# A change to a kernel

A Trainium2 kernel in Tile for eight cores. Each change is traced through the code before it is run; then its result is given, and at the end why.

## The inputs

From the reference program:

~~~python
D_MODEL = 1024
BATCH = 1
SEQ = 512
DEPTH = 2
RET_HEADS = 4
RET_QK_DIM = D_MODEL // RET_HEADS
RET_V_DIM = 2 * RET_QK_DIM
RET_QK_W = RET_HEADS * RET_QK_DIM
RET_V_W = RET_HEADS * RET_V_DIM
RET_CHUNK = 128
ROPE_BASE = 10000.0
SB_HEADS = 16
SB_DIM = 64
SB_W = SB_HEADS * SB_DIM
SB_BLOCK = 128
D_FF = 4 * D_MODEL
N_MOD = 6
EPS = 1e-6
GN_EPS = 1e-5
IN_SPLITS = (RET_QK_W, RET_QK_W, RET_V_W, RET_V_W, SB_W, SB_W, SB_W, D_MODEL, D_MODEL)
IN_W = sum(IN_SPLITS)
kernel_name = "hybrid_retention_stickbreaking_gated_block"
_drawn_inputs = setup_float32
def setup_float32(seed: int = 0) -> dict:
    key = jax.random.key(0)
    ks = jax.random.split(key, 16)
    f32 = jnp.float32
    def w(k, shape, fan_in):
        return jax.random.normal(k, shape, f32) * (fan_in ** -0.5)
    def gain(k, shape):
        return 1.0 + 0.02 * jax.random.normal(k, shape, f32)
    return {
        "x": jax.random.normal(ks[0], (BATCH, SEQ, D_MODEL), f32),
        "c": jax.random.normal(ks[1], (BATCH, D_MODEL), f32),
        "norm_mix_g": gain(ks[2], (DEPTH, D_MODEL)),
        "w_in": w(ks[3], (DEPTH, D_MODEL, IN_W), D_MODEL),
        "w_ret_out": w(ks[4], (DEPTH, RET_V_W, D_MODEL), RET_V_W),
        "w_sb_out": w(ks[5], (DEPTH, SB_W, D_MODEL), SB_W),
        "w_mix_out": w(ks[6], (DEPTH, D_MODEL, D_MODEL), D_MODEL),
        "norm_mlp_g": gain(ks[7], (DEPTH, D_MODEL)),
        "w_up": w(ks[8], (DEPTH, D_MODEL, D_FF), D_MODEL),
        "w_down": w(ks[9], (DEPTH, D_FF, D_MODEL), D_FF),
        "w_ada": w(ks[10], (DEPTH, D_MODEL, N_MOD * D_MODEL), D_MODEL),
        "b_ada": 0.02 * jax.random.normal(ks[11], (DEPTH, N_MOD * D_MODEL), f32),
        "final_g": gain(ks[12], (D_MODEL,)),
    }
def setup_float32(seed=0):
    import zlib
    import numpy as np
    out = dict(_drawn_inputs(seed))
    spreads = {}
    factors = {'norm_mix_g': 3.283, 'norm_mlp_g': 2.876, 'final_g': 2.878}
    for name, (base, spread) in spreads.items():
        noise = np.random.default_rng([zlib.crc32(name.encode()), seed]).standard_normal(out[name].shape)
        drawn = base * np.exp(spread * noise) if base else spread * noise
        out[name] = __import__('jax').numpy.asarray(drawn.astype(out[name].dtype))
    for name, factor in factors.items():
        out[name] = (out[name] * factor).astype(out[name].dtype)
    return out
def setup_inputs():
    return {k: jnp.asarray(v).astype(jnp.bfloat16) for k, v in setup_float32(0).items()}
~~~

## The kernel

This version passes the check below. Parts that the changes do not touch are left out, as marked.

~~~python
import contextlib
import ml_dtypes
import numpy as np
import concourse.bass as bass
from concourse import mybir
BF = mybir.dt.bfloat16
F32 = mybir.dt.float32
F16 = mybir.dt.float16
AF = mybir.ActivationFunctionType
OP = mybir.AluOpType
G8 = [list(range(8))]
CHIP = ("core_a", "core_b", "hbm")
D, T, L = 1024, 512, 2
HT = 256
EPS, GN_EPS = 1e-6, 1e-5
# ... lines 16 to 25 left out
def _consts():
    i = np.arange(128)
    ident = np.eye(128)
    negtri = np.where(i[:, None] >= i[None, :], -1.0, 0.0)
    negones = -np.ones((128, 128))
# ... lines 31 to 36 left out
    dec = []
# ... lines 38 to 44 left out
def kernel(tc, ins, outs):
# ... lines 46 to 48 left out
    with es:
        es.enter_context(nc.allow_low_precision(reason="bf16 matmul operands"))
        wp = es.enter_context(tc.sbuf_pool(name="wp", bufs=1))
        sb = es.enter_context(tc.sbuf_pool(name="sb", bufs=1))
        ps = es.enter_context(tc.psum_pool(name="ps", bufs=1))
# ... lines 54 to 56 left out
        rope_d = nc.inline_tensor(rope_d, name="rope_tab")
        dec_d = nc.inline_tensor(dec_d, name="dec_tab")
        pid = nc.sync.partition_id()
        vpid = nc.vector.partition_id()
        MM = nc.tensor.matmul
# ... lines 62 to 69 stand in the diff
        class Block:
            def __init__(self, outs, stream="M"):
                self.cm = tc.collective(replica_groups=G8, shared_outs=[o[:] for o in outs], sems=len(outs), stream=stream)
                self.cc = self.cm.__enter__()
                self.i = 0
            def send(self, out_ap, in_ap, **kw):
                s = self.cc.sems[self.i]
                self.i += 1
                inc = self.cc.remote_dma_broadcast_einops(out_ap, in_ap, remote_sem=s, **kw)
                self.cc.wait_inc(s, inc, acquire=[out_ap])
            def close(self):
                self.cm.__exit__(None, None, None)
        AGP = dict(repeat="R p f -> S p R f")
        dma = nc.sync.dma_start
        chain = []
        W = [dict(), dict()]
        ada = [[], []]
        def bulk(out, in_, depth=2):
            i = dma(out=out, in_=in_)
            if len(chain) >= depth:
                tc.add_manual_dep(i.ins, chain[-depth].ins.name, mybir.DependencyInfo(mybir.DependencyClass.Sync, mybir.DependencyReason.DATA), reason="bulk depth")
            chain.append(i)
        def load_ada(l, i, depth=2):
            a = S("ada", [128, 2048], bufs=3, name=f"ada{l}{i}")
            for j in range(2):
                bulk(a[:, j * 1024 : (j + 1) * 1024], ins["w_ada"][l, :, i * 2048 + j * 1024 : i * 2048 + (j + 1) * 1024], depth)
            ada[l].append(a)
        def load_win(l, parts, depth=2):
# ... lines 98 to 100 left out
            lay = {
# ... lines 102 to 107 left out
            for nm in parts:
                tot = sum(n for n, _ in lay[nm])
                w[nm] = wp.tile([128, 8, tot], BF, name=f"w{nm}{l}", tag=f"w{nm}")
# ... lines 111 to 115 left out
        def load_rest(l, parts, depth=2):
            w = W[l]
            for nm in parts:
                if nm == "ret":
                    w["ret"] = wp.tile([128, 8, 2, 128], BF, name=f"wret{l}", tag="wret")
                    for k in range(0, 8, 4):
                        bulk(w["ret"][:, k : k + 4], ins["w_ret_out"][l].rearrange("(r p j) n -> p r j n", p=128, j=2)[:, k : k + 4], depth)
                    continue
                nk, n, src = {"sbo": (8, 128, "w_sb_out"), "mix": (8, 128, "w_mix_out"), "up": (8, 512, "w_up"), "dn": (4, 1024, "w_down")}[nm]
                w[nm] = wp.tile([128, nk, n], BF, name=f"w{nm}{l}", tag=f"w{nm}")
                step = max(1, 1024 // n)
                v = ins[src][l].rearrange("(k p) n -> p k n", p=128)
                for k in range(0, nk, step):
                    bulk(w[nm][:, k : k + step], v[:, k : k + step], depth)
# ... lines 130 to 138 stand in the diff
        bt = S("bt", [128, 128])
        dma(out=bt[0:96, :], in_=ins["b_ada"].rearrange("l (j p) -> (l j) p", p=128))
        dma(out=bt[96:112, :], in_=ins["norm_mix_g"].rearrange("l (j p) -> (l j) p", p=128))
        dma(out=bt[112:128, :], in_=ins["norm_mlp_g"].rearrange("l (j p) -> (l j) p", p=128))
# ... lines 143 to 148 stand in the diff
        load_win(0, ("vg",), 4)
# ... lines 150 to 160 stand in the diff
            return t
        one8, epsx, epsg, one1 = const("one8", 1.0, (8, 128)), const("epsx", EPS), const("epsg", GN_EPS), const("one1", 1.0)
        nc.scalar.preload_act_table_set("natural_log_exp_and_others")
        def sigmoid(out_ap, in_ap, n):
            view = (lambda t: t) if len(in_ap.shape) == 2 else (lambda t: t.rearrange("p (a b) -> p a b", a=2))
# ... lines 166 to 172 stand in the diff
        sigmoid(csg[:], cc1[:], 1)
        cact = S("cact", [128, 1])
        V.tensor_tensor(cact[:], cc1[:], csg[:], op=OP.mult)
        own = [S(f"own{l}", [128, 6], F32) for l in range(L)]
        scs = [S(f"scs{l}", [128, 2], F32) for l in range(L)]
        gnf = S("gnf", [128, 5], F32)
        badaT = S("badaT", [128, 136], F32)
        def mod_part(l, lo, hi):
            n = (hi - lo) * 8
            pm = P("t", f"pm{l}{lo}")
            for i in range(n):
                j = lo * 8 + i
                MM(pm[:, i : i + 1], lhsT=ada[l][j // 16][:, (j % 16) * 128 : (j % 16 + 1) * 128], rhs=cact[:], start=True, stop=True)
            part = S(f"modp{l}{lo}", [128, n], F32)
            V.tensor_copy(part[:], pm[:, 0:n])
            allp = S(f"moda{l}{lo}", [128, 8, n], F32, name=f"moda{l}{lo}")
            bl = Block([allp], "C")
            bl.send(allp[:], part[:], **AGP)
            bl.close()
            return allp
        def mod_full(l, lo, hi, allp):
            n = (hi - lo) * 8
            md = S(f"mod{l}{lo}", [128, n], F32)
            V.reduce_sum(md[:], allp[:].rearrange("p r f -> p f r"), axis=mybir.AxisListType.X)
            V.tensor_add(md[:], md[:], badaT[:, l * 48 + lo * 8 : l * 48 + hi * 8])
            o = own[l]
            V.tensor_copy(o[:, lo:hi], md[:].rearrange("p (m d) -> p m d", d=8)[:, :, bass.ds(vpid, 1)].rearrange("p m a -> p (m a)"))
            if lo == 0:
                V.scalar_tensor_tensor(scs[l][:, 0:1], o[:, 1:2], 1.0, gnf[:, l : l + 1], op0=OP.add, op1=OP.mult)
            if hi == 6:
# ... lines 203 to 241 stand in the diff
                p = P("t", f"pxo{hf}", [128, HT], BF)
                for i in range(2):
                    nc.tensor.transpose(p[:, i * 128 : (i + 1) * 128], xo[:, hf * 2 + i, :], ident)
# ... lines 245 to 268 stand in the diff
            ACT(ln[:], pms[:], AF.Ln, bias=epsx[:], scale=1.0 / D)
            rs = S(f"rs{hf}", [128, 1, HT])
            ACT(rs[:, 0, :], ln[:], AF.Exp, scale=-0.5)
            Hn = S(f"H{hf}", [128, 8, HT], name=f"Hn{hf}")
            for k in range(0, 8, 2):
                V.tensor_tensor(X[:, k : k + 2, :], X[:, k : k + 2, :], rs[:].to_broadcast([128, 2, HT]), op=OP.mult)
                for kk in (k, k + 1):
                    V.tensor_scalar(Hn[:, kk, :], X[:, kk, :], md[:, c0 + kk : c0 + kk + 1], None, op0=OP.add)
            return Hn
# ... lines 278 to 291 stand in the diff
            rot = S(f"rot{hf}", [128, 2, 2, HT], name=f"rot{l}{hf}")
            V.tensor_tensor(m[:, 0], qr[:, :, 0, :], cs, op=OP.mult)
            V.tensor_tensor(m[:, 1], qr[:, :, 1, :], sn, op=OP.mult)
            V.tensor_tensor(rot[:, :, 0, :], m[:, 0], m[:, 1], op=OP.subtract)
            V.tensor_tensor(m[:, 2], qr[:, :, 0, :], sn, op=OP.mult)
# ... lines 297 to 315 stand in the diff
                    for i in range(2):
                        MM(p[:, o : o + n], lhsT=q[:, 1, i, j * 128 : (j + 1) * 128], rhs=q[:, 0, i, t0:256], start=(i == 0), stop=(i == 1))
# ... lines 318 to 339 stand in the diff
                    cols = [0, 256, 512] if i == 0 else [128, 384, 640, 768]
                for j, c in enumerate(cols):
                    MM(p[:, i, :], lhsT=Sc[:, c : c + 128], rhs=st["vg", j // 2][:, j % 2, 0:256], start=(j == 0), stop=(j == tt))
            bst = S(f"bst{hf}", [128, 2, 6], F32)
            for i in range(2):
# ... lines 345 to 351 stand in the diff
            mv = S(f"mv{hf}", [128, 2, 2], F32)
            for i in range(2):
                V.bn_aggr(mv[:, i, :], bsp[:, i].rearrange("p a b -> p (a b)"))
            rg = S(f"rg{hf}", [128, 2], F32)
            ACT(rg[:], mv[:, :, 1], AF.Ln, bias=epsg[:])
            ACT(rg[:], rg[:], AF.Exp, scale=-0.5)
            gt = S(f"gt{hf}", [128, 2, 256])
# ... lines 359 to 364 stand in the diff
                    nc.tensor.transpose(pt[:, j, i, :], gt[:, i, :].rearrange("p (e j) -> p j e", j=2)[:, j, :], ident)
            gT = S(f"gT{hf}", [128, 512])
            V.tensor_copy(gT[:], pt[:].rearrange("p j i t -> p (j i t)"))
            bl.send(G[:], gT[:], **AGP)
        def sb_proj(l, hf):
            w = W[l]
            p = P("a", f"psq{l}{hf}")
            for i in range(2):
                for k in range(8):
                    MM(p[:, i * HT : (i + 1) * HT], lhsT=w["sqk"][:, k, i * 128 : (i + 1) * 128], rhs=H[hf][:, k, :], start=(k == 0), stop=(k == 7))
            sq = S(f"sqT{hf}", [128, HT], name=f"sqT{l}{hf}")
            V.tensor_scalar(sq[:], p[:, 0:HT], 0.125 / 64.0, None, op0=OP.mult)
            sk = S(f"skT{hf}", [128, HT], name=f"skT{l}{hf}")
            ACT(sk[:], p[:, HT:512], AF.Copy)
            p = P("a", f"psv{l}{hf}")
            for i in range(2):
                for k in range(8):
                    MM(p[:, i * 128 : (i + 1) * 128], lhsT=H[hf][:, k, i * 128 : (i + 1) * 128], rhs=w["sv"][:, k, :], start=(k == 0), stop=(k == 7))
# ... lines 383 to 446 stand in the diff
        def gates(l, hf):
            p = P("a", f"pg{l}{hf}")
            for i in range(2):
                for k in range(8):
                    MM(p[:, i * HT : (i + 1) * HT], lhsT=W[l]["ga"][:, k, i * 128 : (i + 1) * 128], rhs=H[hf][:, k, :], start=(k == 0), stop=(k == 7))
            th = S(f"th{hf}", [128, 512], name=f"th{l}{hf}")
            sigmoid(th[:], p[:], 512)
            st["th", hf] = th
        def y_proj(l, hf, bl, SB, G, M):
            w = W[l]
            p = P("a", f"py2{l}{hf}")
            for k in range(8):
                MM(p[:, 0:HT], lhsT=w["sbo"][:, k, :], rhs=SB[:, k, :], start=(k == 0), stop=(k == 7))
            for k in range(8):
                for j in range(2):
                    MM(p[:, HT:512], lhsT=w["ret"][:, k, j, :], rhs=G[:, k, j * HT : (j + 1) * HT], start=(k == 0 and j == 0), stop=(k == 7 and j == 1))
            mm = S(f"mm{hf}", [128, 512], F32)
            V.tensor_tensor(mm[:], st["th", hf][:], p[:], op=OP.mult)
            mg = S(f"mg{hf}", [128, HT])
            V.tensor_tensor(mg[:], mm[:, 0:HT], mm[:, HT:512], op=OP.add)
            bl.send(M[:], mg[:], **AGP)
        def mix(l, hf, M):
            p = P("a", f"pmx{l}{hf}")
            for k in range(8):
                MM(p[:, 0:HT], lhsT=W[l]["mix"][:, k, :], rhs=M[:, k, :], start=(k == 0), stop=(k == 7))
            xn = S(f"x{hf}", [128, HT], F32, bufs=2, name="x2")
# ... lines 473 to 507 stand in the diff
                MM(p[:, 0:HT], lhsT=ident, rhs=rd[:, k, :], start=(k == 0), stop=(k == 7))
            xn = S(f"x{hf}", [128, HT], F32, bufs=2, name="x3")
# ... lines 510 to 640 stand in the diff
                    V.tensor_scalar(yo[:], Yv[:, i], rf[:, i : i + 1], None, op0=OP.mult)
                else:
# ... lines 643 to 650 stand in the diff
~~~

## The check

Each version is built for the chip and then run in the instruction-level simulator with its race detector on. The run must end, and the outputs must be finite and agree with the reference within bounds. A version can fail by a data race, a semaphore race, a deadlock, NaN or inf, wrong values, a read of memory that it has not written, or a refusal by the build. The simulator fills memory that was never written with NaN and refuses most reads of bytes that still belong to an earlier tile. Tile gives a tile its slot at its first write; tiles of one tag take their slots in the order in which the code first writes them, while other ready work may be reordered; a deadlock over slots is found when the kernel is built. The race detector takes semaphore waits and drains, with what follows from them, as order. Queue order serves between TensorE's matmuls and transposes, except in the row-tile case below; on another engine it does not order a compute instruction's write after an earlier compute instruction's read, whatever the distance. It also counts as data races, when nothing orders them, two engines on one PSUM bank and 32-partition quadrant, reads included; two matmuls from different row tiles of one tiling mode into one bank and quadrant; and two Pool instructions in which different Q7 cores both read or both write the same 16 partitions, the cores being counted from each operand's start partition. A wait on an engine's compute instruction covers its earlier compute instructions. Most reads of SBUF or PSUM bytes last written under another tensor's name are refused, padding included.

## Change 1, to the kernel above

~~~diff
--- before.py
+++ after.py
@@ -62,8 +62,8 @@
         ACT = nc.scalar.activation
         V = nc.vector
         def P(tag, name, shape=None, dt=F32):
-            bufs = {"z": 2, "a": 2, "o": 1, "t": 1}[tag]
-            shape = shape or ([128, 2, 512] if tag == "z" else [128, 512])
+            bufs = {"a": 6, "o": 1, "t": 1}[tag]
+            shape = shape or [128, 512]
             return ps.tile(list(shape), dt, tag=tag, bufs=bufs, name=name)
         def S(tag, shape, dt=BF, bufs=1, name=None):
             return sb.tile(list(shape), dt, tag=tag, bufs=bufs, name=name or tag)
@@ -130,9 +130,9 @@
         cc1 = S("cc1", [128, 1])
         dma(out=cc1[:], in_=ins["c"].rearrange("a k -> k a"))
         load_ada(0, 0, 6)
-        xs = S("G0", [128, 4, 1024], name="xs")
-        for i in range(4):
-            bulk(xs[:, i, :], ins["x"][0, i * 128 : (i + 1) * 128, :], 6)
+        xs = [S(f"G{i}", [128, 2, 1024], name=f"xs{i}") for i in range(2)]
+        for i in range(2):
+            bulk(xs[0][:, i, :], ins["x"][0, i * 128 : (i + 1) * 128, :], 6)
         cst = wp.tile([128, 640], BF, name="cst")
         dma(out=cst[:], in_=cst_d[:, :])
         ident, negtri, negones, maskb, ones = [cst[:, i * 128 : (i + 1) * 128] for i in range(5)]
@@ -143,6 +143,8 @@
         ft = S("ft", [8, 128])
         dma(out=ft[:], in_=ins["final_g"].rearrange("(j p) -> j p", p=128))
         load_win(0, ("qk",), 4)
+        for i in range(2):
+            bulk(xs[1][:, i, :], ins["x"][0, 256 + i * 128 : 256 + (i + 1) * 128, :], 4)
         rope = wp.tile([128, 2, 512], BF, name="rope")
         bulk(rope[:].rearrange("p a t -> p (a t)"), rope_d[:, :], 4)
         cosT, sinT = rope[:, 0, :], rope[:, 1, :]
@@ -150,11 +152,12 @@
         dec = wp.tile([128, 1280], BF, name="dec")
         bulk(dec[:], dec_d[bass.ds(pid // 2, 1), :, :].rearrange("a p t -> p (a t)"), 4)
         load_win(0, ("sqk", "sv", "ga"), 4)
+        load_rest(0, ("ret", "sbo"))
         load_ada(0, 1)
         load_ada(0, 2)
         xo = S("xo", [128, 4, 128])
         bulk(xo[:], ins["x"][0].rearrange("(t p) d -> p t d", p=128)[:, :, bass.ds(pid * 128, 128)])
-        load_rest(0, ("ret", "sbo", "mix", "up", "dn"))
+        load_rest(0, ("mix", "up", "dn"))
         def const(nm, v, shape=(128, 1)):
             t = S(nm, list(shape), F32)
             V.memset(t[:], v)
@@ -166,7 +169,7 @@
             e = view(S("e", [128, 1024], bufs=2, name="sge")[:, 0:n])
             ACT(e, in_ap, AF.Exp, scale=-1.0)
             V.tensor_scalar(e, e, 1e18, None, op0=OP.min)
-            f = view(S("lnz", [128, 1024], F32, bufs=2, name="sgf")[:, 0:n])
+            f = view(S("lnz", [128, 512], F32, bufs=2, name="sgf")[:, 0:n])
             ACT(f, e, AF.Ln, bias=one1[:])
             ACT(out_ap, f, AF.Exp, scale=-1.0)
         csg = S("csg", [128, 1], F32)
@@ -203,39 +206,40 @@
                 V.scalar_tensor_tensor(scs[l][:, 1:2], o[:, 4:5], 1.0, gnf[:, 2 + l : 3 + l], op0=OP.add, op1=OP.mult)
             return md
         allp0 = mod_part(0, 0, 2)
+        xn = [S(f"SB{i}", [128, 2, 1024], name=f"xn{i}") for i in range(2)]
         ss = S("ss", [128, 4], F32)
-        for i in range(4):
-            junk = S("e", [128, 1024], bufs=2, name="junk")
-            ACT(junk[:], xs[:, i, :], AF.Square, accum_out=ss[:, i : i + 1])
         rst = S("rst", [128, 4], F32)
-        ACT(rst[:], ss[:], AF.Ln, bias=epsx[:], scale=1.0 / D)
-        ACT(rst[:], rst[:], AF.Exp, scale=-0.5)
-        xn = S("G1", [128, 4, 1024], name="xn")
-        for i in range(4):
-            V.tensor_scalar(xn[:, i, :], xs[:, i, :], rst[:, i : i + 1], None, op0=OP.mult)
+        H = [S(f"H{hf}", [128, 8, HT], name=f"Hi{hf}") for hf in range(2)]
+        def x_norm(hf):
+            for i in range(2):
+                c = slice(hf * 2 + i, hf * 2 + i + 1)
+                junk = S("e", [128, 1024], bufs=2, name="junk")
+                ACT(junk[:], xs[hf][:, i, :], AF.Square, accum_out=ss[:, c])
+                ACT(rst[:, c], ss[:, c], AF.Ln, bias=epsx[:], scale=1.0 / D)
+                ACT(rst[:, c], rst[:, c], AF.Exp, scale=-0.5)
+                V.tensor_scalar(xn[hf][:, i, :], xs[hf][:, i, :], rst[:, c], None, op0=OP.mult)
+            px = [P("a", f"px{hf}{q}", [128, 4, HT], BF) for q in range(2)]
+            for i in range(2):
+                for k in range(8):
+                    nc.tensor.transpose(px[k // 4][:, k % 4, i * 128 : (i + 1) * 128], xn[hf][:, i, k * 128 : (k + 1) * 128], ident)
+            return px
+        def x_mod(hf, px):
+            for k in range(8):
+                src = px[k // 4][:, k % 4, :]
+                if k % 2 == 0:
+                    V.tensor_scalar(H[hf][:, k, :], src, a0[:, k : k + 1], md0[:, k : k + 1], op0=OP.mult, op1=OP.add)
+                else:
+                    ACT(H[hf][:, k, :], src, AF.Identity, scale=a0[:, k : k + 1], bias=md0[:, k : k + 1])
+        px = x_norm(0)
         pb = P("t", "pb", [128, 136], BF)
         nc.tensor.transpose(pb[:, 0:128], bt[:], ident)
         nc.tensor.transpose(pb[:, 128:136], ft[:], ident[0:8, 0:8])
         V.tensor_copy(badaT[:], pb[:])
         V.tensor_copy(gnf[:, 0:5], badaT[:, 96:136].rearrange("p (m d) -> p m d", d=8)[:, :, bass.ds(vpid, 1)].rearrange("p m a -> p (m a)"))
-        px = []
-        for q in range(2):
-            p = P("z", f"px{q}", [128, 4, 512], BF)
-            for kk in range(4):
-                for i in range(4):
-                    nc.tensor.transpose(p[:, kk, i * 128 : (i + 1) * 128], xn[:, i, (q * 4 + kk) * 128 : (q * 4 + kk + 1) * 128], ident)
-            px.append(p)
         md0 = mod_full(0, 0, 2, allp0)
         a0 = S("a0", [128, 8], F32)
         V.scalar_tensor_tensor(a0[:], md0[:, 8:16], 1.0, badaT[:, 96:104], op0=OP.add, op1=OP.mult)
-        H = [S(f"H{hf}", [128, 8, HT], name=f"Hi{hf}") for hf in range(2)]
-        for hf in range(2):
-            for k in range(8):
-                src = px[k // 4][:, k % 4, hf * HT : (hf + 1) * HT]
-                if k % 2 == 0:
-                    V.tensor_scalar(H[hf][:, k, :], src, a0[:, k : k + 1], md0[:, k : k + 1], op0=OP.mult, op1=OP.add)
-                else:
-                    ACT(H[hf][:, k, :], src, AF.Identity, scale=a0[:, k : k + 1], bias=md0[:, k : k + 1])
+        x_mod(0, px)
         xT = [None, None]
         def own_x():
             for hf in range(2):
@@ -245,24 +249,23 @@
                 xt = S(f"x{hf}", [128, HT], F32, bufs=2, name=f"xT{hf}")
                 V.tensor_copy(xt[:], p[:])
                 xT[hf] = xt
-        def norm_tiles(hf, nm):
-            return S(f"rows{hf}", [8, HT], F32, name=f"rows{nm}{hf}"), S(f"X{hf}", [128, 8, HT], name=f"X{nm}{hf}")
-        def stat_send(bl, x, hf, rows):
+        def stat_sq(x, hf):
             sq = S(f"sq{hf}", [128, HT])
             ACT(sq[:], x[:], AF.Square)
+            st["sqn", hf] = sq
+        def stat_send(bl, hf, rows):
+            sq = st["sqn", hf]
             pr = P("t", f"pr{hf}", [1, HT])
             MM(pr[:], lhsT=ones[:, 0:1], rhs=sq[:], start=True, stop=True)
             row = S(f"row{hf}", [1, HT], F32)
             V.tensor_copy(row[:], pr[:])
             bl.send(rows[:], row[:], repeat="R p f -> S (R p) f")
-        def norm_send(bl, x, hf, tiles, l, which):
-            rows, X = tiles
+        def norm_send(bl, x, hf, X, l, which):
             xa = S(f"xa{hf}", [128, HT])
             V.tensor_scalar(xa[:], x[:], scs[l][:, which : which + 1], None, op0=OP.mult)
             bl.send(X[:], xa[:], **AGP)
-            stat_send(bl, x, hf, rows)
-        def norm_recv(hf, tiles, md, c0):
-            rows, X = tiles
+            stat_sq(x, hf)
+        def norm_recv(hf, rows, X, md, c0):
             pms = P("t", f"pms{hf}", [128, HT])
             MM(pms[:], lhsT=one8[:], rhs=rows[:], start=True, stop=True)
             ln = S(f"ln{hf}", [128, HT], F32)
@@ -278,14 +281,13 @@
         HS = (slice(0, 256), slice(256, 512))
         st = dict()
         def qk_proj(l, hf):
-            p = P("z", f"pqk{l}{hf}")
+            qr = S("qr", [128, 2, 2, HT])
             for which in range(2):
+                p = P("a", f"pqk{l}{hf}{which}")
                 for i in range(2):
                     for k in range(8):
-                        MM(p[:, which, i * HT : (i + 1) * HT], lhsT=W[l]["qk"][:, k, (which * 2 + i) * 128 : (which * 2 + i + 1) * 128], rhs=H[hf][:, k, :], start=(k == 0), stop=(k == 7))
-            qr = S("qr", [128, 2, 2, HT])
-            ACT(qr[:, 0].rearrange("p a b -> p (a b)"), p[:, 0, :], AF.Copy)
-            ACT(qr[:, 1].rearrange("p a b -> p (a b)"), p[:, 1, :], AF.Copy)
+                        MM(p[:, i * HT : (i + 1) * HT], lhsT=W[l]["qk"][:, k, (which * 2 + i) * 128 : (which * 2 + i + 1) * 128], rhs=H[hf][:, k, :], start=(k == 0), stop=(k == 7))
+                ACT(qr[:, which].rearrange("p a b -> p (a b)"), p[:], AF.Copy)
             cs = cosT[:, HS[hf]].rearrange("p (a b) -> p a b", a=1).to_broadcast([128, 2, HT])
             sn = sinT[:, HS[hf]].rearrange("p (a b) -> p a b", a=1).to_broadcast([128, 2, HT])
             m = S("rm", [128, 4, 2, HT])
@@ -297,19 +299,21 @@
             V.tensor_tensor(m[:, 3], qr[:, :, 1, :], cs, op=OP.mult)
             V.tensor_tensor(rot[:, :, 1, :], m[:, 2], m[:, 3], op=OP.add)
             st["rot", hf] = rot
-        def vg_proj(l, hf):
-            vg = S(f"vg{hf}", [128, 2, 512], name=f"vg{l}{hf}")
-            for i in range(2):
-                p = P("a", f"pvg{l}{hf}{i}")
-                for k in range(8):
-                    MM(p[:], lhsT=H[hf][:, k, i * 128 : (i + 1) * 128], rhs=W[l]["vg"][:, k, :], start=(k == 0), stop=(k == 7))
-                ACT(vg[:, i, :], p[:], AF.Copy)
-            sg = S(f"sg{hf}", [128, 2, 256], name=f"sg{l}{hf}")
-            sigmoid(sg[:], vg[:, :, 256:512], 512)
-            V.tensor_tensor(sg[:], sg[:], vg[:, :, 256:512], op=OP.mult)
-            st["vg", hf], st["sg", hf] = vg, sg
+        def vg_proj(l, hf, i):
+            if i == 0:
+                st["vg", hf] = S(f"vg{hf}", [128, 2, 512], name=f"vg{l}{hf}")
+            vg = st["vg", hf]
+            p = P("a", f"pvg{l}{hf}{i}")
+            for k in range(8):
+                MM(p[:], lhsT=H[hf][:, k, i * 128 : (i + 1) * 128], rhs=W[l]["vg"][:, k, :], start=(k == 0), stop=(k == 7))
+            ACT(vg[:, i, :], p[:], AF.Copy)
+            if i == 1:
+                sg = S(f"sg{hf}", [128, 2, 256], name=f"sg{l}{hf}")
+                sigmoid(sg[:], vg[:, :, 256:512], 512)
+                V.tensor_tensor(sg[:], sg[:], vg[:, :, 256:512], op=OP.mult)
+                st["sg", hf] = sg
         def ret_scores(l, hf):
-            q, qa = st["rot", hf], None
+            q = st["rot", hf]
             if hf == 0:
                 p = P("a", f"pS{l}0")
                 for j, (o, n, t0) in enumerate([(0, 256, 0), (256, 128, 128)]):
@@ -318,22 +322,21 @@
                 Sc = S("ScA", [128, 384], name=f"ScA{l}")
                 V.tensor_tensor(Sc[:], p[:, 0:384], dec[:, 0:384], op=OP.mult)
             else:
-                p = P("z", f"pS{l}1")
-                pf = p[:].rearrange("p a b -> p (a b)")
                 Sc = S("ScB", [128, 896], name=f"ScB{l}")
-                for j, (o, n, t0) in enumerate([(0, 256, 0), (256, 256, 0), (512, 256, 0), (768, 128, 128)]):
-                    kt = st["rot", j // 2]
-                    for i in range(2):
-                        MM(pf[:, o : o + n], lhsT=kt[:, 1, i, (j % 2) * 128 : (j % 2 + 1) * 128], rhs=q[:, 0, i, t0:256], start=(i == 0), stop=(i == 1))
-                for o, n in ((0, 512), (512, 384)):
-                    V.tensor_tensor(Sc[:, o : o + n], pf[:, o : o + n], dec[:, 384 + o : 384 + o + n], op=OP.mult)
+                for c0, part in ((0, [(0, 256, 0, 0), (256, 256, 0, 1)]), (512, [(0, 256, 0, 2), (256, 128, 128, 3)])):
+                    p = P("a", f"pS{l}1{c0}")
+                    for o, n, t0, j in part:
+                        kt = st["rot", j // 2]
+                        for i in range(2):
+                            MM(p[:, o : o + n], lhsT=kt[:, 1, i, (j % 2) * 128 : (j % 2 + 1) * 128], rhs=q[:, 0, i, t0:256], start=(i == 0), stop=(i == 1))
+                    n = 512 if c0 == 0 else 384
+                    V.tensor_tensor(Sc[:, c0 : c0 + n], p[:, 0:n], dec[:, 384 + c0 : 384 + c0 + n], op=OP.mult)
             st["Sc", hf] = Sc
         def ret_out(l, hf, bl, gnt):
             Sc = st["Sc", hf]
             p = P("o", f"po{l}{hf}", [128, 2, 256])
             for i in range(2):
                 tt = hf * 2 + i
-                cols = [i * 128, 256][0:1] if (hf == 0 and i == 0) else None
                 if hf == 0:
                     cols = [0] if i == 0 else [128, 256]
                 else:
@@ -345,7 +348,7 @@
                 V.bn_stats(bst[:, i, :], p[:, i, :])
             bl.send(gnt[:], bst[:].rearrange("p a b -> p (a b)"), **AGP)
             st["po", hf] = p
-        def ret_gate(l, hf, bl, gnt, G):
+        def ret_gate(l, hf, gnt):
             p = st["po", hf]
             bsp = S(f"bsp{hf}", [128, 2, 2, 6], F32)
             V.tensor_copy(bsp[:], gnt[:, bass.ds((vpid // 2) * 2, 2), :].rearrange("p r (t s) -> p t r s", t=2))
@@ -359,6 +362,9 @@
             for i in range(2):
                 V.tensor_scalar(gt[:, i, :], p[:, i, :], mv[:, i, 0:1], rg[:, i : i + 1], op0=OP.subtract, op1=OP.mult)
             V.tensor_tensor(gt[:], gt[:], st["sg", hf][:], op=OP.mult)
+            st["gt", hf] = gt
+        def ret_send(l, hf, bl, G):
+            gt = st["gt", hf]
             pt = P("t", f"pt{l}{hf}", [128, 2, 2, 128], BF)
             for j in range(2):
                 for i in range(2):
@@ -383,64 +389,53 @@
             sv = S(f"sv{hf}", [128, 2, 128], name=f"sv{l}{hf}")
             ACT(sv[:].rearrange("p a b -> p (a b)"), p[:, 0:256], AF.Copy)
             st["sq", hf], st["sk", hf], st["sv", hf] = sq, sk, sv
-        LAY = ([(0, 256, 0), (256, 128, 128)], [(0, 256, 0), (256, 256, 0), (512, 256, 0), (768, 128, 128)])
-        def zmm(pf, hf, hh, j, base, closing, close):
+        LAY = (
+            [[(0, 0, 256, 0), (1, 256, 128, 128)]],
+            [[(0, 0, 256, 0), (1, 256, 256, 0)], [(2, 0, 256, 0), (3, 256, 128, 128)]],
+        )
+        def zmm(p, hf, hh, blk, close):
             hs = slice(hh * 64, (hh + 1) * 64)
-            o, n, t0 = LAY[hf][j]
-            o += base
+            j, o, n, t0 = blk
             diag = j >= 2 * hf
-            MM(pf[:, o : o + n], lhsT=st["sk", j // 2][hs, (j % 2) * 128 : (j % 2 + 1) * 128], rhs=st["sq", hf][hs, t0:256], start=True, stop=(close and not diag))
+            MM(p[:, o : o + n], lhsT=st["sk", j // 2][hs, (j % 2) * 128 : (j % 2 + 1) * 128], rhs=st["sq", hf][hs, t0:256], start=True, stop=(close and not diag))
             if diag:
-                MM(pf[:, o : o + 128], lhsT=ident, rhs=maskb, start=False, stop=close)
-        def sb_z(l, hf, hh=None):
-            nh = 2 if hf == 0 else 1
-            p = P("z", f"z{l}{hf}{hh}")
-            pf = p[:].rearrange("p a b -> p (a b)")
-            for b in range(nh):
-                for j in range(len(LAY[hf])):
-                    zmm(pf, hf, b if hf == 0 else hh, j, b * 512, None, True)
-            if hf == 0:
-                cut = lambda t: t[:, :, 0:384]
-                sh = [128, 2, 384]
-                mk = lambda tag, dt: S(tag, [128, 1024], dt, bufs=2)[:, 0:768].rearrange("p (a b) -> p a b", a=2)
-            else:
-                cut = lambda t: t[:].rearrange("p a b -> p (a b)")[:, 0:896]
-                sh = [128, 896]
-                mk = lambda tag, dt: S(tag, [128, 1024], dt, bufs=2)[:, 0:896]
-            e = mk("e", BF)
-            ACT(e, cut(p), AF.Exp, scale=64.0)
-            V.tensor_scalar(e, e, 1e18, None, op0=OP.min)
-            ln1 = mk("lnz", F32)
-            ACT(ln1, e, AF.Ln, bias=one1[:])
-            sp = S(f"sp{hf}", sh, F16, bufs=1 + hf, name="sp")
-            V.scalar_tensor_tensor(sp[:], ln1, 1.0 / 64.0, cut(p), op0=OP.mult, op1=OP.max)
-            st["sp", hf, hh] = sp
-        def sb_r(l, hf, hh=None):
-            nh = 2 if hf == 0 else 1
-            sp = st["sp", hf, hh]
-            p = P("z", f"r{l}{hf}{hh}")
-            pf = p[:].rearrange("p a b -> p (a b)")
-            lay = LAY[hf]
-            for b in range(nh):
-                spf = sp[:, b, :] if hf == 0 else sp[:]
-                for j, (o, n, t0) in enumerate(lay):
-                    last = j == len(lay) - 1
-                    zmm(pf, hf, b if hf == 0 else hh, j, b * 512, None, False)
-                    MM(pf[:, b * 512 + o : b * 512 + o + n], lhsT=negtri, rhs=spf[:, o : o + n], start=False, stop=last)
-                    for jj in range(j + 1, len(lay)):
-                        oo, nn, tt0 = lay[jj]
-                        MM(pf[:, b * 512 + o + tt0 - t0 : b * 512 + o + n], lhsT=negones, rhs=spf[:, oo : oo + nn], start=False, stop=(jj == len(lay) - 1))
-            A = S(f"A{hf}", [128, 2, 384] if hf == 0 else [128, 896], bufs=1 + hf, name="A")
-            ACT(A[:], p[:, :, 0:384] if hf == 0 else pf[:, 0:896], AF.Exp, scale=64.0)
-            st["A", hf, hh] = A
+                MM(p[:, o : o + 128], lhsT=ident, rhs=maskb, start=False, stop=close)
+        def sb_z(l, hf, hh):
+            for b, bank in reversed(list(enumerate(LAY[hf]))):
+                n = bank[-1][1] + bank[-1][2]
+                p = P("a", f"z{l}{hf}{hh}{b}")
+                for blk in bank:
+                    zmm(p, hf, hh, blk, True)
+                e = S("e", [128, 1024], bufs=2)[:, 0:n]
+                ACT(e, p[:, 0:n], AF.Exp, scale=64.0)
+                V.tensor_scalar(e, e, 1e18, None, op0=OP.min)
+                ln1 = S("lnz", [128, 512], F32, bufs=2, name="ln1")[:, 0:n]
+                ACT(ln1, e, AF.Ln, bias=one1[:])
+                sp = S(f"sp{hf}{b}", [128, n], F16, bufs=2, name="sp")
+                V.scalar_tensor_tensor(sp[:], ln1, 1.0 / 64.0, p[:, 0:n], op0=OP.mult, op1=OP.max)
+                st["sp", hf, hh, b] = sp
+        def sb_r(l, hf, hh):
+            flat = [(b, blk) for b, bank in enumerate(LAY[hf]) for blk in bank]
+            for b, bank in reversed(list(enumerate(LAY[hf]))):
+                n_all = bank[-1][1] + bank[-1][2]
+                p = P("a", f"r{l}{hf}{hh}{b}")
+                for blk in bank:
+                    j, o, n, t0 = blk
+                    zmm(p, hf, hh, blk, False)
+                    later = [f for f in flat if f[1][0] > j]
+                    MM(p[:, o : o + n], lhsT=negtri, rhs=st["sp", hf, hh, b][:, o : o + n], start=False, stop=not later)
+                    for b2, (j2, o2, n2, u0) in reversed(later):
+                        MM(p[:, o + u0 - t0 : o + n], lhsT=negones, rhs=st["sp", hf, hh, b2][:, o2 : o2 + n2], start=False, stop=(j2 == j + 1))
+                A = S(f"A{hf}{b}", [128, n_all], bufs=2, name="A")
+                ACT(A[:], p[:, 0:n_all], AF.Exp, scale=64.0)
+                st["A", hf, hh, b] = A
         def sb_av(l, hf, bl, SB):
             yp = P("a", f"py{l}{hf}")
+            flat = [(b, blk) for b, bank in enumerate(LAY[hf]) for blk in bank]
             for hh in range(2):
                 hs = slice(hh * 64, (hh + 1) * 64)
-                A = st["A", 0, None][:, hh, :] if hf == 0 else st["A", 1, hh][:]
-                lay = LAY[hf]
-                for j, (o, n, t0) in enumerate(lay):
-                    MM(yp[hs, t0:256], lhsT=st["sv", j // 2][:, j % 2, hs], rhs=A[:, o : o + n], start=(j == 0), stop=(j == len(lay) - 1))
+                for b, (j, o, n, t0) in flat:
+                    MM(yp[hs, t0:256], lhsT=st["sv", j // 2][:, j % 2, hs], rhs=st["A", hf, hh, b][:, o : o + n], start=(j == 0), stop=(j == len(flat) - 1))
             ysb = S(f"ysb{hf}", [128, HT], name=f"ysb{l}{hf}")
             V.tensor_copy(ysb[:], yp[:, 0:HT])
             bl.send(SB[:], ysb[:], **AGP)
@@ -473,35 +468,32 @@
             V.scalar_tensor_tensor(xn[:], p[:, 0:HT], own[l][:, 2:3], xT[hf][:], op0=OP.mult, op1=OP.add)
             xT[hf] = xn
         def up(l, hf, H2):
-            p = P("z", f"pu{l}{hf}")
             u = S(f"u{hf}", [128, 4, HT])
             for f2 in range(2):
+                p = P("a", f"pu{l}{hf}{f2}")
                 for f in range(2):
                     c = (f2 * 2 + f) * 128
                     for k in range(8):
-                        MM(p[:, f2, f * HT : (f + 1) * HT], lhsT=W[l]["up"][:, k, c : c + 128], rhs=H2[:, k, :], start=(k == 0), stop=(k == 7))
+                        MM(p[:, f * HT : (f + 1) * HT], lhsT=W[l]["up"][:, k, c : c + 128], rhs=H2[:, k, :], start=(k == 0), stop=(k == 7))
                 r = S("relu", [128, 512], bufs=2)
-                ACT(r[:], p[:, f2, :], AF.Relu)
+                ACT(r[:], p[:], AF.Relu)
                 V.tensor_tensor(u[:, f2 * 2 : f2 * 2 + 2, :].rearrange("p a b -> p (a b)"), r[:], r[:], op=OP.mult)
             st["u", hf] = u
-        def down(l, hf, part):
+        def down(l, hf, bl, rd):
             u = st["u", hf]
-            if part == 0:
-                st["pd", hf] = S(f"H{hf}", [128, 8, HT], name=f"pd{l}{hf}")
-            pd = st["pd", hf]
-            p = P("z", f"pd{l}{hf}{part}")
-            for s2 in range(2):
+            pd = S(f"H{hf}", [128, 8, HT], name=f"pd{l}{hf}")
+            for s2 in range(4):
+                p = P("a", f"pd{l}{hf}{s2}")
                 for s in range(2):
-                    c = part * 4 + s2 * 2 + s
+                    c = s2 * 2 + s
                     for f in range(4):
-                        MM(p[:, s2, s * HT : (s + 1) * HT], lhsT=W[l]["dn"][:, f, c * 128 : (c + 1) * 128], rhs=u[:, f, :], start=(f == 0), stop=(f == 3))
-                dst = pd[:, part * 4 + s2 * 2 : part * 4 + s2 * 2 + 2, :].rearrange("p a b -> p (a b)")
-                if s2 == 0:
-                    ACT(dst, p[:, s2, :], AF.Copy)
+                        MM(p[:, s * HT : (s + 1) * HT], lhsT=W[l]["dn"][:, f, c * 128 : (c + 1) * 128], rhs=u[:, f, :], start=(f == 0), stop=(f == 3))
+                dst = pd[:, s2 * 2 : s2 * 2 + 2, :].rearrange("p a b -> p (a b)")
+                if s2 % 2 == 0:
+                    ACT(dst, p[:], AF.Copy)
                 else:
-                    V.tensor_copy(dst, p[:, s2, :])
-        def down_send(bl, hf, rd):
-            bl.send(rd[:], st["pd", hf][:], rearrange="R p S f -> S p R f")
+                    V.tensor_copy(dst, p[:])
+            bl.send(rd[:], pd[:], rearrange="R p S f -> S p R f")
         def down_sum(l, hf, rd):
             p = P("a", f"psm{l}{hf}")
             for k in range(8):
@@ -510,131 +502,108 @@
             V.scalar_tensor_tensor(xn[:], p[:, 0:HT], own[l][:, 5:6], xT[hf][:], op0=OP.mult, op1=OP.add)
             xT[hf] = xn
         mods = {}
-        tl = None
-        for l in range(L):
-            gnt = [S(f"gnt{hf}", [128, 8, 12], F32, name=f"gnt{l}{hf}") for hf in range(2)]
-            G = [S(f"G{hf}", [128, 8, 512], name=f"G{l}{hf}") for hf in range(2)]
-            SB = [S(f"SB{hf}", [128, 8, HT], name=f"SB{l}{hf}") for hf in range(2)]
-            if l == 0:
-                bl = Block([gnt[0], gnt[1], SB[0], G[0], G[1], SB[1]])
-                for hf in range(2):
-                    qk_proj(l, hf)
-                for hf in range(2):
-                    vg_proj(l, hf)
-                for hf in range(2):
-                    ret_scores(l, hf)
-                    ret_out(l, hf, bl, gnt[hf])
-                    if hf == 0:
-                        sb_proj(l, 0)
-                        ret_gate_first = True
-                        sb_z(l, 0)
-                        sb_proj(l, 1)
-                        sb_r(l, 0)
-                sb_z(l, 1, 0)
-                sb_z(l, 1, 1)
-            else:
-                bl = blk2
-                H[0] = norm_recv(0, tl[0], mods[1], 0)
-                qk_proj(l, 0)
-                vg_proj(l, 0)
-                down_sum(0, 1, rd[1])
-                norm_send(bl, xT[1], 1, tl[1], 1, 0)
-                bl.close()
-                bl = Block([gnt[0], SB[0], G[0], gnt[1], G[1], SB[1]])
-                ret_scores(l, 0)
-                sb_proj(l, 0)
-                ret_out(l, 0, bl, gnt[0])
-                H[1] = norm_recv(1, tl[1], mods[1], 0)
-                sb_z(l, 0)
-                qk_proj(l, 1)
-                sb_r(l, 0)
-                vg_proj(l, 1)
-                sb_av(l, 0, bl, SB[0])
-                ret_gate(l, 0, bl, gnt[0], G[0])
-                ret_scores(l, 1)
-                sb_proj(l, 1)
-                ret_out(l, 1, bl, gnt[1])
-                sb_z(l, 1, 0)
-                sb_z(l, 1, 1)
-            if l == 0:
-                gates(l, 0)
-                sb_av(l, 0, bl, SB[0])
-                sb_r(l, 1, 0)
-                ret_gate(l, 0, bl, gnt[0], G[0])
-                gates(l, 1)
-                ret_gate(l, 1, bl, gnt[1], G[1])
-                sb_r(l, 1, 1)
-            else:
-                gates(l, 0)
-                sb_r(l, 1, 0)
-                ret_gate(l, 1, bl, gnt[1], G[1])
-                gates(l, 1)
-                sb_r(l, 1, 1)
-            sb_av(l, 1, bl, SB[1])
-            bl.close()
-            if l == 0:
-                own_x()
-                md = mod_part(0, 2, 6)
-                mods[0] = mod_full(0, 2, 6, md)
-                for i in range(3):
-                    load_ada(1, i)
-                load_win(1, ("qk", "vg", "sqk", "sv", "ga"))
-            M = [S(f"M{hf}", [128, 8, HT], name=f"M{l}{hf}") for hf in range(2)]
-            tl = [norm_tiles(hf, f"m{l}") for hf in range(2)]
-            bl = Block([M[0], M[1], tl[0][1], tl[0][0], tl[1][1], tl[1][0]])
-            y_proj(l, 0, bl, SB[0], G[0], M[0])
-            y_proj(l, 1, bl, SB[1], G[1], M[1])
-            for hf in range(2):
-                mix(l, hf, M[hf])
-                norm_send(bl, xT[hf], hf, tl[hf], l, 1)
-            bl.close()
-            if l == 0:
-                md = mod_part(1, 0, 6)
-                mods[1] = mod_full(1, 0, 6, md)
-            last = l == L - 1
-            md2, c2 = (mods[0], 8) if l == 0 else (mods[1], 24)
-            rd = [S(f"M{hf}", [128, 8, HT], name=f"rd{l}{hf}") for hf in range(2)]
-            H2 = [None, None]
-            H2[0] = norm_recv(0, tl[0], md2, c2)
-            up(l, 0, H2[0])
-            H2[1] = norm_recv(1, tl[1], md2, c2)
-            if not last:
-                tl = [norm_tiles(hf, f"n{l}") for hf in range(2)]
-                blk2 = bl = Block([rd[0], rd[1], tl[0][1], tl[0][0], tl[1][1], tl[1][0]])
-            else:
-                rows = [S(f"rows{hf}", [8, HT], F32, name=f"rowsf{hf}") for hf in range(2)]
-                Y = [S(f"X{hf}", [128, 8, HT], name=f"Y{hf}") for hf in range(2)]
-                bl = Block([rd[0], rd[1], rows[0], Y[0], rows[1], Y[1]])
-            down(l, 0, 0)
-            down(l, 0, 1)
-            down_send(bl, 0, rd[0])
-            up(l, 1, H2[1])
-            down(l, 1, 0)
-            down(l, 1, 1)
-            down_send(bl, 1, rd[1])
-            if not last:
-                load_rest(1, ("ret", "sbo", "mix", "up", "dn"))
-                down_sum(l, 0, rd[0])
-                norm_send(bl, xT[0], 0, tl[0], 1, 0)
-        def fin_send(hf):
-            down_sum(1, hf, rd[hf])
-            stat_send(bl, xT[hf], hf, rows[hf])
-            y = S(f"xa{hf}", [128, HT], name="yf")
-            V.tensor_scalar(y[:], xT[hf][:], gnf[:, 4:5], None, op0=OP.mult)
-            pt = P("t", f"ptf{hf}", [128, HT], BF)
-            for i in range(2):
-                nc.tensor.transpose(pt[:, i * 128 : (i + 1) * 128], y[:, i * 128 : (i + 1) * 128], ident)
-            yt = S(f"yt{hf}", [128, HT])
-            V.tensor_copy(yt[:], pt[:])
-            bl.send(Y[hf][:], yt[:], **AGP)
+        def xtile(hf, nm):
+            return S(f"rows{hf}", [8, HT], F32, name=f"rows{nm}{hf}"), S(f"X{hf}", [128, 8, HT], name=f"X{nm}{hf}")
+        def gtiles(l, hf):
+            return S(f"gnt{hf}", [128, 8, 12], F32, name=f"gnt{l}{hf}"), S(f"G{hf}", [128, 8, 512], name=f"G{l}{hf}"), S(f"SB{hf}", [128, 8, HT], name=f"SB{l}{hf}")
+        def phase(x, lx, y, ly):
+            nm = f"{lx}{ly}"
+            o1, o2 = [], []
+            fin = x is not None and lx == L - 1
+            if x is not None:
+                M = S(f"M{x}", [128, 8, HT], name=f"M{nm}")
+                r1, X1 = xtile(x, f"a{nm}")
+                o1 += [M, X1, r1]
+            if y is not None:
+                gnt, G, SB = gtiles(ly, y)
+                o1 += [gnt]
+            b1 = Block(o1)
+            if x is not None:
+                y_proj(lx, x, b1, st["SBt", x], st["Gt", x], M)
+            if y is not None:
+                if y == 0 and ly == 0:
+                    pass
+                elif ly == 0:
+                    x_mod(1, st["px1"])
+                else:
+                    H[y] = norm_recv(y, *st["Xt", y], mods[ly], 0)
+                qk_proj(ly, y)
+                if y == 0 and ly == 0:
+                    st["px1"] = x_norm(1)
+            if x is not None:
+                if lx == 0 and x == 0:
+                    mods[0] = mod_full(0, 2, 6, st["allp"])
+                mix(lx, x, M)
+                norm_send(b1, xT[x], x, X1, lx, 1)
+            if y is not None:
+                vg_proj(ly, y, 0)
+            if x is not None:
+                stat_send(b1, x, r1)
+            if y is not None:
+                ret_scores(ly, y)
+                vg_proj(ly, y, 1)
+                sb_proj(ly, y)
+                ret_out(ly, y, b1, gnt)
+            b1.close()
+            if x is not None:
+                R = S(f"M{x}", [128, 8, HT], name=f"R{nm}")
+                o2 += [R]
+            if y is not None:
+                o2 += [SB, G]
+            if x is not None:
+                r2, X2 = xtile(x, f"b{nm}")
+                o2 += [r2, X2] if fin else [X2, r2]
+            b2 = Block(o2)
+            if y is not None:
+                sb_z(ly, y, 0)
+                sb_z(ly, y, 1)
+            if x is not None:
+                md, c2 = (mods[0], 8) if lx == 0 else (mods[1], 24)
+                H2 = norm_recv(x, r1, X1, md, c2)
+                up(lx, x, H2)
+            if y is not None:
+                sb_r(ly, y, 0)
+                ret_gate(ly, y, gnt)
+                sb_r(ly, y, 1)
+            if x is not None:
+                down(lx, x, b2, R)
+            if y is not None:
+                sb_av(ly, y, b2, SB)
+                ret_send(ly, y, b2, G)
+                st["SBt", y], st["Gt", y] = SB, G
+            if x is not None:
+                down_sum(lx, x, R)
+                if not fin:
+                    norm_send(b2, xT[x], x, X2, lx + 1, 0)
+                else:
+                    stat_sq(xT[x], x)
+            if y is not None:
+                gates(ly, y)
+            if x is not None:
+                if not fin:
+                    stat_send(b2, x, r2)
+                    st["Xt", x] = (r2, X2)
+                else:
+                    stat_send(b2, x, r2)
+                    y_ = S(f"xa{x}", [128, HT], name="yf")
+                    V.tensor_scalar(y_[:], xT[x][:], gnf[:, 4:5], None, op0=OP.mult)
+                    pt = P("a", f"ptf{x}", [128, HT], BF)
+                    for i in range(2):
+                        nc.tensor.transpose(pt[:, i * 128 : (i + 1) * 128], y_[:, i * 128 : (i + 1) * 128], ident)
+                    yt = S(f"yt{x}", [128, HT])
+                    V.tensor_copy(yt[:], pt[:])
+                    b2.send(X2[:], yt[:], **AGP)
+                    st["fin", x] = (r2, X2)
+            b2.close()
         def fin_recv(hf):
+            rows, Y = st["fin", hf]
             p = P("t", f"pf{hf}", [128, 2])
             for i in range(2):
-                MM(p[:, i : i + 1], lhsT=rows[hf][:, i * 128 : (i + 1) * 128], rhs=one8[:, 0:1], start=True, stop=True)
+                MM(p[:, i : i + 1], lhsT=rows[:, i * 128 : (i + 1) * 128], rhs=one8[:, 0:1], start=True, stop=True)
             rf = S(f"rf{hf}", [128, 2], F32)
             ACT(rf[:], p[:], AF.Ln, bias=epsx[:], scale=1.0 / D)
             ACT(rf[:], rf[:], AF.Exp, scale=-0.5)
-            Yv = Y[hf][:].rearrange("p r (t d) -> p t r d", t=2)
+            Yv = Y[:].rearrange("p r (t d) -> p t r d", t=2)
             for i in range(2):
                 yo = S("e", [128, 8, 128], bufs=2, name=f"yo{hf}{i}")
                 if i == 0:
@@ -643,8 +612,18 @@
                     ACT(yo[:], Yv[:, i], AF.Copy, scale=rf[:, i : i + 1])
                 t0 = hf * HT + i * 128
                 dma(out=out[0, t0 : t0 + 128, :].rearrange("p (r d) -> p r d", r=8), in_=yo[:])
-        fin_send(0)
-        fin_send(1)
-        bl.close()
+        phase(None, "s", 0, 0)
+        own_x()
+        st["allp"] = mod_part(0, 2, 6)
+        for i in range(3):
+            load_ada(1, i)
+        load_win(1, ("qk", "vg", "sqk", "sv", "ga"))
+        load_rest(1, ("ret", "sbo", "mix", "up", "dn"))
+        phase(0, 0, 1, 0)
+        md = mod_part(1, 0, 6)
+        mods[1] = mod_full(1, 0, 6, md)
+        phase(1, 0, 0, 1)
+        phase(0, 1, 1, 1)
+        phase(1, 1, None, "e")
         fin_recv(0)
         fin_recv(1)
~~~

### Trace

1. The hunks, in order.
   - `P`: tag "z" (2 × 2 banks) is gone and "a" grows from 2 to 6 bufs; "o" and "t" stay at 1.
   - `xs` becomes two tiles under tags G0/G1, and the load of its second half moves after `load_win(0, ("qk",))`.
   - `load_rest(0, ...)` is split; "lnz" shrinks to [128, 512].
   - `xn` moves to tags SB0/SB1; `x_norm` and `x_mod` handle one half each.
   - `stat_sq` is split from `stat_send`; `norm_send` no longer sends rows.
   - `qk_proj`, `vg_proj`, `ret_scores`, `up`, `down`, `sb_z` and `sb_r` use one-bank tiles; `ret_gate` is split.
   - The layer loop becomes five `phase(x, lx, y, ly)` calls, with `mod_part`/`mod_full` and the loads placed between them.

2. PSUM total. An "a" tile is at most 512 fp32 = 2 KiB, and `px` is [128, 4, 256] bf16 = 2 KiB. That makes 6 + 1 + 1 = 8 banks, exactly the eight that the Trainium skill's PSUM page gives. It fits.

3. Do the accumulation groups still hold in one bank? In `sb_r` with hf=1, bank b=1 takes block j=2 (o=0, n=256), then j=3 (o=256, n=128). For j=2: `zmm` with start=True, the mask, `negtri`, then `negones` from j=3 at columns 0+128..256, width 128 = n2, with stop since j2 == j+1. Only then does j=3 start. The PSUM page says a starting matmul clears bits over the bank, not data, so the finished j=2 sums stay. `sb_av` starts at j=0 over columns 0:256, and the two heads use partitions 0-63 and 64-127, different quadrants. Closed.

4. Row tiles: `zmm` has K=64 at partition 0 or 64 according to hh. Each `p` is named with hh and serves one head, so the two row tiles never share a live bank. Closed.

5. Scores for hf=1: the c0=512 part fills 0:256 (j=2) and 256:384 (j=3), and `dec[:, 896:1280]` has 384 columns. These widths agree, and `ret_out` columns 640 and 768 fall inside the 896 of `ScB`. Closed.

6. Semaphores per Block. For x and y both present, b1 has [M, X1, r1, gnt], four semaphores; the sends are M in `y_proj`, X1 in `norm_send`, r1 in `stat_send`, gnt in `ret_out`. b2 has [R, SB, G, X2, r2]; the sends are `down`, `sb_av`, `ret_send`, `norm_send`, `stat_send`. In a final phase the list is `[r2, X2]` and the sends are rows, then Y. Each send has its own semaphore.

7. Slots held across phases. `st["px1"]` keeps two "a" banks from phase 1 until `x_mod(1, ...)` in phase 2, leaving four to rotate. `y_proj` between them needs one and does not wait for `x_mod`. X2 shares tag X{x} with X1, and b2 opens before `norm_recv(x, r1, X1, ...)`; that read depends on b1's arrivals, not on a b2 send, so no printed line closes a cycle.

8. Weights: `load_win(1, ...)` and `load_rest(1, ...)` now stand before `phase(0, 0, 1, 0)`, which still reads W[0]. With one buffer per tag the new load waits for the old tile's readers. Does any of those readers need a later load? `qk_proj(0, 1)` needs `W[0]["qk"]` and `H[1]`; layer 1 parameters come from `ada[1]`, which stands earlier in the bulk chain. `wret1` waits for `y_proj(0, 1)` in phase 3, and phase 4 is its first reader. No cycle.

9. Now each name read in `phase`, with who writes it. `own[0][:, 2:3]` and `[:, 5:6]`: `mods[0] = mod_full(0, 2, 6, st["allp"])` runs in phase 2 before `mix`, and writes columns 2..5. `scs[0][:, 1:2]` is written in that call under `if hi == 6`, before `norm_send(b1, xT[x], x, X1, lx, 1)`. Good.

10. The second `norm_send` in phase 2: x=0, lx=0, so `fin = x is not None and lx == L - 1` is 0 == 1, False. The branch taken is `norm_send(b2, xT[x], x, X2, lx + 1, 0)`, that is l=1, which=0. Inside, `V.tensor_scalar(xa[:], x[:], scs[l][:, which : which + 1], None, op0=OP.mult)` reads `scs[1][:, 0:1]`.

11. Who writes `scs[1][:, 0:1]`? Only `mod_full`, under `if lo == 0`: `V.scalar_tensor_tensor(scs[l][:, 0:1], o[:, 1:2], 1.0, gnf[:, l : l + 1], ...)`. For l=1 that is `mod_full(1, 0, 6, md)`. The calls run: `phase(None, "s", 0, 0)`, `mod_part(0, 2, 6)`, loads, `phase(0, 0, 1, 0)`, and only then `md = mod_part(1, 0, 6)` and `mods[1] = mod_full(1, 0, 6, md)`.

12. Could reordering save it? Dependencies follow code order: the read is traced first and the later write becomes write-after-read, so it cannot be moved ahead. Could another line fill `scs[1]`? It is made by `S(f"scs{l}", [128, 2], F32)` without a memset. The other write, column 1, sits in the same late `mod_full` call. In the removed code `mods[1] = mod_full(1, 0, 6, md)` ran before `norm_send(bl, xT[0], 0, tl[0], 1, 0)`, so the order was lost here. The suspicion stands.

13. The remaining place: phase 3 (x=1, lx=0) makes the same read for half 1, but after the write. `norm_recv(y, ..., mods[1], 0)` for ly=1 also comes after. Only half 0 is hit.

14. Weighing. The read of `scs[1][:, 0:1]` in phase 2 precedes its only writer on every schedule and on all eight cores. It holds no written data for that tile, and a tile gets its slot only at its first write, so a build stop or NaN downstream are other ways it could show. The nearest expected form is a refused read of memory never written. Steps 2-8 found nothing that would come sooner.

Verdict before the run: it reads memory that it has not written, or goes out of bounds (chance of passing: 4 in 100).

### Result

The version read memory that it had not written, or went out of bounds.

~~~text
concourse.bass_interp.WorkerFailure: Worker process crashed during simulation: 1 (exit code 1), 2 (exit code 1), 3 (exit code 1), 4 (exit code 1), 5 (exit code 1), 6 (exit code 1), 7 (exit code 1), 8 (exit code 1)
Worker 1 raised RuntimeError: Attempt to read data for sbuf tensor scs1_201 (id: 39) accessed memory that's uninitialized
(The other workers' errors are in this exception's `raised`, and on stderr.)
~~~

## Trying a fix

Steps 10 to 12 found this. The message's `scs1_201` is `scs[1]`: `norm_send(b2, xT[x], x, X2, lx + 1, 0)` in `phase(0, 0, 1, 0)` reads its column 0 before `mod_full(1, 0, 6, md)` has written it. Both modulation calls have to stand before that phase.

~~~diff
--- before.py
+++ after.py
@@ -620,7 +620,7 @@
         load_win(1, ("qk", "vg", "sqk", "sv", "ga"))
         load_rest(1, ("ret", "sbo", "mix", "up", "dn"))
-        phase(0, 0, 1, 0)
         md = mod_part(1, 0, 6)
         mods[1] = mod_full(1, 0, 6, md)
+        phase(0, 0, 1, 0)
         phase(1, 0, 0, 1)
         phase(0, 1, 1, 1)
~~~

`mod_full(1, 0, 6, md)` now writes `scs[1]` before its first reader. `mod_part(1, 0, 6)` needs only `ada[1]`, whose loads stand earlier in the bulk chain and wait for `mod_part(0, 2, 6)` at most, so no cycle arises. Tags and space totals stay the same. The remaining risk is a second fault in the five phases that the crash hid. Chance of passing: 73 in 100.

The patched version passed the check.

The pass confirms that the moved calls cure the read; the patched version was not run on a chip. "Both modulation calls have to stand before that phase" is too strong: inside it, between `b1.close()` and `b2 = Block(o2)`, would do. "needs only `ada[1]`" omits `cact`, and its loads also wait on earlier `bulk` copies. The move gives up tracing layer 1's modulation after phase 2's work.

## Why change 1 failed

Tile takes dependencies from the order in which the code traces accesses, so a read traced before the only writer of its bytes gets no dependency on that writer. The refusal comes from the simulator. Before the change, `mods[1]` was computed ahead of the first layer-1 `norm_send`.

A chip would be harmed (not run): from the code, layer 1's first half would be scaled by whatever bytes lay there.

The trace in hindsight. The forecast before the run of change 1 was right. Steps 10 to 12 decided it: the branch taken with `lx + 1`, the single writer under `if lo == 0`, and the call order. The result settles step 14's doubt between "a build stop or NaN" and a refused read: the build went through and the simulator refused the read.

Step 13, that "Only half 0 is hit", fits the code: in `phase(1, 0, 0, 1)` the same read follows the write. The failing run stopped too early to show it; the patched version passes with that order unchanged. The slot arguments of steps 7 and 8 are borne out by the same pass, since the patch leaves the order of those tiles' lines alone. The trace named no second fault, and none showed.

To carry over. When a layer loop is rewritten as phases that mix two layers, list every per-layer tile that a phase reads, those with index `lx + 1` first, and check that a write of the bytes read is traced before each read.
